# A change to a kernel

A Trainium2 kernel in raw Bass for eight cores. Each change is traced through the code before it is run; then its result is given, and at the end why.

## The inputs

From the reference program:

~~~python
D_MODEL = 1024
BATCH = 4
SEQ = 8192
DEPTH = 1
HEAD_DIM = 64
A_Q_HEADS = 8
A_KV_HEADS = 2
A_HALF_WINDOW = 128
B_HEADS = 8
B_PATTERNS = ((128, 1), (512, 4), (2048, 16))
D_FF = 2816
ROPE_THETA = 10000.0
NORM_EPS = 1e-6
FFN_RES_WEIGHT = 0.5
A_Q_W = A_Q_HEADS * HEAD_DIM
A_KV_W = A_KV_HEADS * HEAD_DIM
B_W = B_HEADS * HEAD_DIM
IN_W = A_Q_W + 2 * A_KV_W + 3 * B_W
MIX_W = A_Q_W + B_W
def setup_inputs(seed: int = 0) -> dict:
    key = jax.random.key(seed)
    ks = jax.random.split(key, 16)
    f32 = jnp.float32
    nrm = lambda k, shape, scale: jax.random.normal(k, shape, f32) * scale
    gain = lambda k: 1.0 + 0.02 * jax.random.normal(k, (DEPTH, D_MODEL), f32)
    x = jax.random.normal(ks[0], (BATCH, SEQ, D_MODEL), f32)
    offsets = jax.random.randint(ks[1], (BATCH, 1), 0, 4096, dtype=jnp.int32)
    positions = (jnp.arange(SEQ, dtype=jnp.int32)[None, :] + offsets).astype(jnp.int32)
    return {
        "x": x,
        "positions": positions,
        "norm_ffn1": gain(ks[2]),
        "w_gate1": nrm(ks[3], (DEPTH, D_MODEL, D_FF), D_MODEL ** -0.5),
        "w_up1": nrm(ks[4], (DEPTH, D_MODEL, D_FF), D_MODEL ** -0.5),
        "w_down1": nrm(ks[5], (DEPTH, D_FF, D_MODEL), D_FF ** -0.5),
        "norm_mix": gain(ks[6]),
        "w_in": nrm(ks[7], (DEPTH, D_MODEL, IN_W), D_MODEL ** -0.5),
        "a_sink": nrm(ks[8], (DEPTH, A_Q_HEADS), 0.5),
        "w_out": nrm(ks[9], (DEPTH, MIX_W, D_MODEL), MIX_W ** -0.5),
        "norm_ffn2": gain(ks[10]),
        "w_gate2": nrm(ks[11], (DEPTH, D_MODEL, D_FF), D_MODEL ** -0.5),
        "w_up2": nrm(ks[12], (DEPTH, D_MODEL, D_FF), D_MODEL ** -0.5),
        "w_down2": nrm(ks[13], (DEPTH, D_FF, D_MODEL), D_FF ** -0.5),
        "norm_final": 1.0 + 0.02 * jax.random.normal(ks[14], (D_MODEL,), f32),
    }
~~~

## The kernel

This version passes the check below. Parts that the changes do not touch are left out, as marked.

~~~python
import contextlib
import math
import numpy as np
import concourse.bass as bass
import concourse.mybir as mybir
from concourse.bass_utils import run_bass_kernel_spmd
F32 = mybir.dt.float32
BF16 = mybir.dt.bfloat16
I32 = mybir.dt.int32
ALU = mybir.AluOpType
AF = mybir.ActivationFunctionType
P = 128
DM = 1024
DFF = 2816
NFC = 22
NDC = 8
SEQ = 8192
BATCH = 4
OWN = 4096
LOC = 5120
TT = 512
EPS = 1e-6
INW = 2304
# ... lines 24 to 31 left out
NSUB2 = OWN // P
# ... lines 33 to 40 left out
VROW = 650
# ... lines 42 to 44 left out
class Arena:
    def __init__(self, off=0):
        self.off = off
    def get(self, nbytes):
        o = (self.off + 63) // 64 * 64
        self.off = o + nbytes
        assert self.off <= SB_BYTES, self.off
        return o
# ... lines 53 to 55 left out
    return dict(kind=kind, k=k, q=q, col=col, n=n, kn=kn, blk=blk, outs=outs)
# ... lines 57 to 60 left out
    def d1(jj, col, left, right, kn=P):
# ... lines 62 to 77 left out
    def d4(b, jj, col, left, right, kn=P):
# ... lines 79 to 85 left out
    def d16(a, b, which, col, kn=P):
# ... lines 87 to 132 left out
        one = [pc(1, 0, 0, 2), pc(-1, 384, 0, 0), pc(2, 512, 1, 3), pc(4, 896, 3, 3)]
        name = "A0"
    else:
        one = [pc(1, 0, 0, 2), pc(4, 384, 3, 3), pc(2, 512, 1, 3)]
        name = "A1"
    two = [pc(0, 0, 0, 1), pc(3, 256, 2, 3)]
# ... lines 139 to 142 left out
MASK_AT = {}
NMASK = 0
# ... lines 145 to 155 left out
    for si, su in enumerate(supers):
# ... lines 157 to 183 left out
def build_program():
    nc = bass.Bass("TRN2", target_bir_lowering=False)
    def din(name, shape, dt=F32):
        return nc.dram_tensor(name, shape, dt, kind="ExternalInput")
# ... lines 188 to 191 left out
    mask_d = din("masks", [P, NMASK])
    gains_d = din("gains", [4, DM])
    sink_d = din("a_sink", [1, 8])
# ... lines 195 to 202 left out
    out_d = nc.dram_tensor("out", [OWN, DM], F32, kind="ExternalOutput")
    x1_d = nc.dram_tensor("x1s", [LOC, DM], F32, kind="Internal")
    qk_d = nc.dram_tensor("qks", [NCH, P, LOC], BF16, kind="Internal")
# ... lines 206 to 212 stand in the diff
    wg2b_d = nc.dram_tensor("w_gate2_b", [DM, DFF], BF16, kind="Internal")
    wu2b_d = nc.dram_tensor("w_up2_b", [DM, DFF], BF16, kind="Internal")
    wd2b_d = nc.dram_tensor("w_down2_b", [DFF, DM], BF16, kind="Internal")
    SUPERS, BATCHES, LD_END = attention_table()
    with contextlib.ExitStack() as stack:
# ... lines 218 to 222 left out
        def A32(off, dims, p0=0, n=P):
            return bass.AP(big32, p0 * ROW32 + off // 4, [[ROW32, n]] + [list(d) for d in dims])
        def A16(off, dims, p0=0, n=P):
            return bass.AP(big16, p0 * ROW16 + off // 2, [[ROW16, n]] + [list(d) for d in dims])
        def AI(off, dims, p0=0, n=P):
            return bass.AP(bigi, p0 * ROW32 + off // 4, [[ROW32, n]] + [list(d) for d in dims])
        def PS32(bank, dims, off=0, p0=0, n=P):
            return bass.AP(ps32, p0 * 4096 + bank * 512 + off, [[4096, n]] + [list(d) for d in dims])
        def PS16(bank, dims, off=0, p0=0, n=P):
            return bass.AP(ps16, p0 * 8192 + bank * 1024 + off, [[8192, n]] + [list(d) for d in dims])
        def DR(t, off, dims):
            return bass.AP(t, off, [list(d) for d in dims])
        def sem(name):
            return stack.enter_context(nc.semaphore(name))
        base = Arena()
        o_ident = base.get(P * 2)
        o_small = base.get(1024)
        ident = A16(o_ident, [[1, P]])
# ... lines 241 to 243 left out
        def ffn_layout(tag, arena, wdr, gain_k, src_d, dst_d, n_tiles, final, weights=None):
# ... lines 245 to 255 left out
            F.hT = [arena.get(NDC * TT * 2) for _ in range(2)]
            F.act = arena.get(NFC * TT * 2)
            F.sg = arena.get(TT * 4)
# ... lines 259 to 264 stand in the diff
            F.s_xn = [sem(tag + "_xn%d" % i) for i in range(2)]
            F.s_xr = [sem(tag + "_xr%d" % i) for i in range(2)]
            F.s_st = [sem(tag + "_store%d" % i) for i in range(2)]
# ... lines 268 to 284 left out
        def order_norm(i, n_tiles, f):
            if i + 1 >= n_tiles:
                return None
            if f in (1, 6, 11, 16):
                return ((f - 1) // 5, 0)
            if f in (5, 10, 15, 20):
                return ((f - 5) // 5, 1)
            return None
        def pool_ffn_weights(e, F):
            for g in range(4):
                for (w_d, o_w) in ((F.wdr[0], F.wg), (F.wdr[1], F.wu)):
                    e.dma_start(out=A16(o_w + g * 704 * 2, [[DFF, NDC], [1, 704]]),
                                in_=DR(w_d, g * 704, [[DFF, P], [P * DFF, NDC], [1, 704]])).then_inc(F.s_w[g], 16)
            e.wait_ge(r_st, 48)
# ... lines 299 to 316 stand in the diff
                for f in range(NFC):
                    n = i * NFC + f
# ... lines 319 to 329 left out
                    for dc in range(NDC):
                        ins = e.matmul(out=PS32(2 + f % 2, [[1, TT]]), lhsT=A16(F.wu + (dc * DFF + f * P) * 2, [[1, P]]),
                                       rhs=A16(hT + dc * TT * 2, [[1, TT]]), start=(dc == 0), stop=(dc == NDC - 1))
# ... lines 333 to 339 stand in the diff
                for s in range(4):
                    for hf in range(2):
# ... lines 342 to 344 left out
                        for f in range(NFC):
                            ins = e.matmul(out=PS32(4 + m % 3, [[1, 512]]),
                                           lhsT=A16(F.act + (f * TT + s * P) * 2, [[1, P]]),
                                           rhs=A16(F.wd + (f * DM + hf * 512) * 2, [[1, 512]]),
                                           start=(f == 0), stop=(f == NFC - 1))
# ... lines 350 to 376 stand in the diff
                    e.wait_ge(F.s_g, n + 1)
                    if n:
                        e.wait_ge(F.s_a, n)
                    e.activation(out=A32(F.sg, [[1, TT]]), in_=PS32(f % 2, [[1, TT]]), func=AF.Silu).then_inc(F.s_sg, 1)
# ... lines 381 to 389 stand in the diff
                        ss = A32(o_small + 4 * (128 + k % 64), [[1, 1]])
                        e.wait_ge(F.s_r, 2 * k + 2)
                        e.activation(out=A16(F.junk, [[1, DM]]), in_=A32(F.xr[k % 2], [[1, DM]]), func=AF.Square,
# ... lines 393 to 411 stand in the diff
                    e.wait_ge(F.s_sg, n + 1)
                    e.wait_ge(F.s_u, n + 1)
                    e.tensor_tensor(out=A16(F.act + f * TT * 2, [[1, TT]]), in0=A32(F.sg, [[1, TT]]),
# ... lines 415 to 421 stand in the diff
                    e.wait_ge(F.s_xr[k % 2], 16 * (k // 2 + 1))
# ... lines 423 to 430 left out
                    if F.final:
                        ss = A32(o_small + 4 * (128 + k % 64), [[1, 1]])
                        xa = A32(xr, [[1, DM]])
                        e.wait_ge(F.s_frt, k + 1)
                        e.reciprocal(out=ss, in_=ss).then_inc(F.s_frc, 1)
                        e.wait_ge(F.s_frc, k + 1)
# ... lines 437 to 469 stand in the diff
                    k = i * 4 + s
                    if k >= 2:
# ... lines 472 to 477 stand in the diff
        o_invf = o_small + 4 * 250
# ... lines 479 to 481 left out
        r_st = sem("rope_store")
        def dve_rope(e):
            cnt = [0]
            def step(ins):
                cnt[0] += 1
                ins.then_inc(r_ang, 1)
            fl = lambda o: A32(o, [[1, RN]])
            e.wait_ge(r_in, 32)
            step(e.tensor_copy(fl(R_V), AI(R_M, [[1, RN]])))
            e.wait_ge(r_ang, 1)
            step(e.tensor_scalar(out=fl(R_ANG), in0=fl(R_V), scalar1=A32(o_invf, [[1, 1]]), scalar2=None, op0=ALU.mult))
            C1 = 6.28125
            C2 = 2 * math.pi - C1
            for shift in (0.0, math.pi / 2):
                e.wait_ge(r_ang, cnt[0])
                step(e.tensor_scalar(out=fl(R_V), in0=fl(R_ANG), scalar1=1.0 / (2 * math.pi),
                                     scalar2=0.5 + shift / (2 * math.pi), op0=ALU.mult, op1=ALU.add))
                e.wait_ge(r_ang, cnt[0])
                step(e.tensor_copy(AI(R_KI, [[1, RN]]), fl(R_V)))
                e.wait_ge(r_ang, cnt[0])
                step(e.tensor_copy(fl(R_V), AI(R_KI, [[1, RN]])))
                e.wait_ge(r_ang, cnt[0])
                if shift:
                    e.wait_ge(r_sin, 2)
                step(e.scalar_tensor_tensor(out=fl(R_U), in0=fl(R_V), scalar=-C1, in1=fl(R_ANG), op0=ALU.mult, op1=ALU.add))
                e.wait_ge(r_ang, cnt[0])
                step(e.scalar_tensor_tensor(out=fl(R_U), in0=fl(R_V), scalar=-C2, in1=fl(R_U), op0=ALU.mult, op1=ALU.add))
                e.wait_ge(r_ang, cnt[0])
                step(e.tensor_scalar(out=fl(R_M), in0=fl(R_U), scalar1=-math.pi - shift, scalar2=None, op0=ALU.is_lt))
                e.wait_ge(r_ang, cnt[0])
                step(e.scalar_tensor_tensor(out=fl(R_U), in0=fl(R_M), scalar=2 * math.pi, in1=fl(R_U), op0=ALU.mult, op1=ALU.add))
            assert cnt[0] == 16
        def act_rope(e):
            fl = lambda o: A32(o, [[1, RN]])
            e.wait_ge(r_ang, 9)
            e.activation(out=fl(R_SIN), in_=fl(R_U), func=AF.Sin, bias=0.0, scale=1.0).then_inc(r_sin, 1)
            e.activation(out=fl(R_NSIN), in_=fl(R_U), func=AF.Sin, bias=0.0, scale=-1.0).then_inc(r_sin, 1)
            e.wait_ge(r_ang, 16)
            e.activation(out=fl(R_COS), in_=fl(R_U), func=AF.Sin, bias=math.pi / 2, scale=1.0).then_inc(r_sin, 1)
# ... lines 521 to 523 left out
        def sp_rope_out(e):
# ... lines 525 to 530 stand in the diff
        CASTS = [(win_d, winb_d, INW, j, c_win) for j in range(8)] + [(wout_d, woutb_d, DM, j, c_wout) for j in range(8)]
# ... lines 532 to 542 stand in the diff
        o_sinT = ap.get(LOC * 4)
# ... lines 544 to 548 left out
        NR, NG, NV = 3, 4, 3
        ap = Arena(F1.act)
        o_tC = [ap.get(TT * 4) for _ in range(NR)]
        o_tS = [ap.get(TT * 4) for _ in range(NR)]
        o_stg = [ap.get(TT * 2) for _ in range(NG)]
        o_vrow = [ap.get(VROW * 2) for _ in range(NV)]
# ... lines 555 to 561 stand in the diff
        p_rc = sem("p_recip")
# ... lines 563 to 565 left out
        p_mm = sem("p_chunk")
        p_mul = sem("p_cos_mul")
        p_sm = sem("p_sin_mul")
        p_add = sem("p_rope_add")
# ... lines 570 to 573 left out
        p_one = sem("p_ones")
        p_st = [sem("p_v_store%d" % i) for i in range(NV)]
        p_qs = [sem("p_qk_store%d" % i) for i in range(NG)]
        SHUF = [(i + 16) % 32 for i in range(32)]
        CHUNKS = [TILE_CH.get(T, tuple(range(NCH))) for T in range(NT1)]
        CHUNK0 = [sum(len(c) for c in CHUNKS[:T]) for T in range(NT1 + 1)]
        NCHK = CHUNK0[NT1]
# ... lines 581 to 632 left out
        def act_proj(e):
            def stats(k):
                ss = A32(o_small + 4 * (64 + k), [[1, 1]])
                e.wait_ge(p_xa[k % 4], 16 * (k // 4 + 1))
                if k >= 2:
                    e.wait_ge(p_tr, k - 1)
                e.activation(out=A16(o_hb[k % 2], [[1, DM]]), in_=A32(o_xa[k % 4], [[1, DM]]), func=AF.Square,
                             scale=1.0 / 32.0, accum_out=ss).then_inc(p_sq, 1)
                e.wait_ge(p_sq, k + 1)
                e.activation(out=ss, in_=ss, func=AF.Sqrt, bias=EPS, scale=1.0).then_inc(p_rt, 1)
            def evac(k):
                T, s = k // 4, k % 4
                e.wait_ge(p_tr, k + 1)
                e.copy(out=A16(o_hT2[T % 2] + s * P * 2, [[TT, NDC], [1, P]]),
                       in_=PS16(7, [[P, NDC], [1, P]])).then_inc(p_hT, 1)
            e.wait_ge(F1.s_u, F1.n * NFC)
            e.wait_ge(c_win, 16 * 8)
# ... lines 650 to 665 stand in the diff
                    if i in tr_at(T):
# ... lines 667 to 682 left out
        def dve_p_norm(e, k):
            ss = A32(o_small + 4 * (64 + k), [[1, 1]])
            e.wait_ge(p_rt, k + 1)
            e.reciprocal(out=ss, in_=ss).then_inc(p_rc, 1)
            e.wait_ge(p_rc, k + 1)
            if k == 0:
                e.wait_ge(p_gain, 16)
# ... lines 690 to 697 stand in the diff
                    n = CHUNK0[T] + i
# ... lines 699 to 711 stand in the diff
                o, c, s = o_stg[n % NG], o_tC[n % NR], o_tS[n % NR]
                if ch in (4, 9, 10, 11, 12):
                    e.tensor_tensor(out=A16(o, [[1, TT]]), in0=A32(c, [[1, TT]]), in1=A32(s, [[1, TT]]),
                                    op=ALU.add).then_inc(p_add, 1)
# ... lines 716 to 733 stand in the diff
            if k >= 36:
                e.wait_ge(F1.s_st[k % 2], 16 * (k // 2 + 1))
            e.dma_start(out=A32(o_xa[k % 4], [[1, DM]]),
                        in_=DR(x1_d, k * P * DM, [[DM, P], [1, DM]])).then_inc(p_xa[k % 4], 16)
        def sp_proj_start(e):
# ... lines 739 to 742 left out
        def sp_proj(e):
            seq = [(T, ch) for T in range(NT1) for ch in CHUNKS[T]]
            def store(n):
                T, ch = seq[n]
                e.wait_ge(p_add, n + 1)
                e.dma_start(out=DR(qk_d, ch * P * LOC + T * TT, [[LOC, P], [1, TT]]),
# ... lines 749 to 754 stand in the diff
                    if i in norm_at(T) and T + 2 < NT1:
# ... lines 756 to 772 left out
        aa = Arena(F1.wg)
# ... lines 774 to 777 left out
        aa = Arena(F1.wd)
        o_msk = aa.get(NMASK * 2)
        o_QE = [aa.get(OWN * 2) for _ in range(2)]
        o_QO = [aa.get(OWN * 2) for _ in range(2)]
        assert aa.off <= F1.xn[0]
# ... lines 783 to 791 stand in the diff
        a_zq = sem("a_q_zeroed")
        a_zes = sem("a_sink_zeroed")
        a_sink_s = sem("a_sink")
# ... lines 795 to 797 left out
        a_lv1 = sem("a_vB_d1")
        a_lv4 = sem("a_vB_d4")
        a_lv16 = sem("a_vB_d16")
        a_lvA = sem("a_vA_load")
        a_S = sem("a_scores")
        a_E = sem("a_exp")
# ... lines 804 to 810 stand in the diff
        a_rb = sem("a_rden_spread")
        a_cm = sem("a_normalized")
# ... lines 813 to 815 left out
        LDS = [("B", 0, c) for c in range(4)] + [("A", 0, c) for c in range(4)] + [("B", 1, c) for c in range(4)]
# ... lines 817 to 819 left out
        def load_qk(e, ld):
# ... lines 821 to 828 left out
            if kind == "B":
                k0, nk = (1024, 4096) if hf else (0, 3072)
                e.dma_start(out=A16(o_K[sl], [[1, nk]]),
                            in_=DR(qk_d, (9 + c) * P * LOC + k0, [[LOC, P], [1, nk]])).then_inc(a_ld[sl], 16)
# ... lines 833 to 853 stand in the diff
                bt = BATCHES[i]
                su = bt["su"]
                sl = su["ld"] % 2
# ... lines 857 to 897 left out
            for i in range(NBAT + LAG):
                if i < NBAT:
                    scores(i)
                if i >= LAG:
                    if BATCHES[i - LAG]["first"]:
# ... lines 903 to 908 stand in the diff
                    e.wait_ge(a_O, i - NPT + 1)
                e.activation(out=A16(o_pT[i % NPT], [[1, bt["n"]]], n=bt["kn"]),
                             in_=PS32(2 * (i % 2), [[1, bt["n"]]], n=bt["kn"]), func=AF.Exp, scale=0.125).then_inc(a_E, 1)
# ... lines 912 to 915 left out
        def dve_attn(e):
            def evac(i):
                bt = BATCHES[i]
# ... lines 919 to 928 stand in the diff
                        h = su["c"] + 4 * su["odd"]
                        e.tensor_scalar(out=out, in0=PS32(4 + b, [[1, 512]], n=65), scalar1=A32(o_es + 4 * h, [[1, 1]], n=65),
                                        scalar2=None, op0=ALU.add).then_inc(a_ev, 1)
            def recip(s):
# ... lines 933 to 943 stand in the diff
                    e.wait_ge(a_E, i + 1)
                    for mi, (col, name, dims) in enumerate(bt["masks"]):
# ... lines 946 to 950 left out
                if 1 <= i <= NBAT and BATCHES[i - 1]["ends"]:
                    if BATCHES[i - 1]["su"]["i"] == 8 and BATCHES[i - 1]["tl"] == 0:
                        e.wait_ge(a_es, 1)
                    evac(i - 1)
# ... lines 955 to 963 stand in the diff
                    e.wait_ge(a_cs[s % 2], 16 * (s // 2))
                if su["kind"] == "B":
# ... lines 966 to 972 stand in the diff
                e.dma_start(out=DR(cat_d, (ch * P + 64 * su["odd"]) * OWN + su["hf"] * 2048, [[OWN, 64], [1, 2048]]),
# ... lines 974 to 997 stand in the diff
                if s >= 2:
                    e.wait_ge(a_cm, s - 1)
                e.dma_start(out=A32(o_RB[s % 2], [[1, 2048]], n=64),
                            in_=DR(rden_d, s * 2048, [[0, 64], [1, 2048]])).then_inc(a_rb, 16)
        def attn_done(e):
            for sl in range(2):
                e.wait_ge(a_cs[sl], 16 * (NSUP // 2))
# ... lines 1005 to 1015 stand in the diff
        o_mm = sem("o_proj")
        o_r = sem("o_resid")
        o_st = [sem("o_store%d" % i) for i in range(NX)]
# ... lines 1019 to 1021 left out
        def pe_out(e):
            e.wait_ge(o_wo_s, 16)
            for k in range(NSUB2):
# ... lines 1025 to 1027 left out
                for hh in range(2):
                    m = 2 * k + hh
                    if m >= 4:
                        e.wait_ge(o_r, m - 3)
                    for cc in range(NDC):
                        ins = e.matmul(out=PS32(m % 4, [[1, 512]]),
# ... lines 1034 to 1041 stand in the diff
                    e.wait_ge(o_mm, m + 1)
                    xh = A32(o_x[k % NX] + hh * 2048, [[1, 512]])
                    e.tensor_tensor(out=xh, in0=PS32(m % 4, [[1, 512]]), in1=xh, op=ALU.add).then_inc(o_r, 1)
        def pool_out(e):
            for k in range(NSUB2):
                e.wait_ge(o_r, 2 * k + 2)
                e.dma_start(out=x_rows(k), in_=A32(o_x[k % NX], [[1, DM]])).then_inc(o_st[k % NX], 16)
        def act_out(e):
            e.wait_ge(c_wout, 16 * 8)
# ... lines 1051 to 1056 stand in the diff
            for hf in range(2):
                e.dma_start(out=A16(F2.wd + hf * 11 * DM * 2, [[DM, 11], [1, DM]]),
                            in_=DR(F2.wdr[2], hf * 11 * P * DM, [[DM, P], [P * DM, 11], [1, DM]])).then_inc(F2.s_wd, 16)
        def sp_out(e):
# ... lines 1061 to 1068 left out
            for k in range(NX):
# ... lines 1070 to 1088 stand in the diff
            pe_attn(e)
            attn_done(e)
            pe_out(e)
# ... lines 1092 to 1108 stand in the diff
            attn_done(e)
# ... lines 1110 to 1113 left out
        def _(e):
            e.dma_start(out=A16(o_ident, [[1, P]]), in_=ident_d.ap()).then_inc(s_const, 16)
# ... lines 1116 to 1138 stand in the diff
    return nc
# ... lines 1140 to 1161 left out
    cols = []
# ... lines 1163 to 1186 left out
    ident = np.eye(P, dtype=np.float32)
# ... lines 1188 to 1202 left out
        b, hf = c // 2, c % 2
# ... lines 1204 to 1220 left out
        b, hf = c // 2, c % 2
# ... lines 1222 to 1227 left out
~~~

## The check

Each version is built for the chip and then run in the instruction-level simulator with its race detector on. The run must end, and the outputs must be finite and agree with the reference within bounds. A version can fail by a data race, a semaphore race, a deadlock, NaN or inf, wrong values, a read of memory that it has not written, or a refusal by the build. The simulator fills memory that was never written with NaN and refuses most reads of bytes that still belong to an earlier tile.

## Change 1, to the kernel above

~~~diff
--- before.py
+++ after.py
@@ -206,7 +206,7 @@
     v_d = nc.dram_tensor("vs", [LOC, VROW], BF16, kind="Internal")
     cat_d = nc.dram_tensor("cats", [8, P, OWN], BF16, kind="Internal")
     cs_d = nc.dram_tensor("ropes", [3, 32, LOC], F32, kind="Internal")
-    den_d = nc.dram_tensor("dens", [32, 2048], F32, kind="Internal")
+    rt_d = nc.dram_tensor("rope_tables", [2, P, LOC], F32, kind="Internal")
     rden_d = nc.dram_tensor("rdens", [32, 2048], F32, kind="Internal")
     winb_d = nc.dram_tensor("w_in_b", [DM, INW], BF16, kind="Internal")
     woutb_d = nc.dram_tensor("w_out_b", [DM, DM], BF16, kind="Internal")
@@ -259,6 +259,7 @@
             F.junk = arena.get(DM * 2)
             F.gain = arena.get(DM * 4)
             F.fgain = arena.get(DM * 4) if final else None
+            F.end = arena.off
             F.s_w = [sem(tag + "_gate_up_w%d" % g) for g in range(4)]
             F.s_wd = sem(tag + "_down_w")
             F.s_gain = sem(tag + "_gain")
@@ -299,18 +300,49 @@
             for hf in range(2):
                 e.dma_start(out=A16(F.wd + hf * 11 * DM * 2, [[DM, 11], [1, DM]]),
                             in_=DR(F.wdr[2], hf * 11 * P * DM, [[DM, P], [P * DM, 11], [1, DM]])).then_inc(F.s_wd, 16)
+        def ffn_transposes(e, F, k):
+            e.wait_ge(F.s_h, k + 1)
+            if k:
+                e.wait_ge(F.s_hT, k)
+            for dc in range(NDC):
+                ins = e.transpose(out=PS16(7, [[1, P]], off=dc * P), in_=A16(F.h[k % 2] + dc * P * 2, [[1, P]]),
+                                  identity=ident)
+            ins.then_inc(F.s_tr, 1)
+        def ffn_stats(e, F, k):
+            ss = A32(o_small + 4 * (k % 256), [[1, 1]])
+            e.wait_ge(F.s_xn[k % 2], 16 * (k // 2 + 1))
+            if k >= 2:
+                e.wait_ge(F.s_tr, k - 1)
+            e.activation(out=A16(F.h[k % 2], [[1, DM]]), in_=A32(F.xn[k % 2], [[1, DM]]), func=AF.Square, scale=1.0 / 32.0,
+                         accum_out=ss).then_inc(F.s_sq, 1)
+            e.wait_ge(F.s_sq, k + 1)
+            e.activation(out=ss, in_=ss, func=AF.Sqrt, bias=EPS, scale=1.0).then_inc(F.s_rt, 1)
+        def ffn_evac(e, F, k):
+            i, s = k // 4, k % 4
+            e.wait_ge(F.s_tr, k + 1)
+            e.copy(out=A16(F.hT[i % 2] + s * P * 2, [[TT, NDC], [1, P]]),
+                   in_=PS16(7, [[P, NDC], [1, P]])).then_inc(F.s_hT, 1)
+        def ffn_norm(e, F, k):
+            ss = A32(o_small + 4 * (k % 256), [[1, 1]])
+            if k == 0:
+                e.wait_ge(F.s_gain, 32 if F.final else 16)
+            e.wait_ge(F.s_rt, k + 1)
+            e.reciprocal(out=ss, in_=ss).then_inc(F.s_rc, 1)
+            e.wait_ge(F.s_rc, k + 1)
+            e.scalar_tensor_tensor(out=A16(F.h[k % 2], [[1, DM]]), in0=A32(F.xn[k % 2], [[1, DM]]), scalar=ss,
+                                   in1=A32(F.gain, [[1, DM]]), op0=ALU.mult, op1=ALU.mult).then_inc(F.s_h, 1)
+        def ffn_load_gain(e, F):
+            e.dma_start(out=A32(F.gain, [[1, DM]]), in_=DR(gains_d, F.gk * DM, [[0, P], [1, DM]])).then_inc(F.s_gain, 16)
+            if F.final:
+                e.dma_start(out=A32(F.fgain, [[1, DM]]), in_=DR(gains_d, 3 * DM, [[0, P], [1, DM]])).then_inc(F.s_gain, 16)
+        def ffn_load_xn(e, F, k):
+            if k >= 4 * F.n:
+                return
+            if k >= 2:
+                e.wait_ge(F.s_h, k - 1)
+            e.dma_start(out=A32(F.xn[k % 2], [[1, DM]]),
+                        in_=DR(F.src, k * P * DM, [[DM, P], [1, DM]])).then_inc(F.s_xn[k % 2], 16)
         def pe_ffn(e, F, tail=None):
-            def transposes(i, s):
-                k = i * 4 + s
-                e.wait_ge(F.s_h, k + 1)
-                if k:
-                    e.wait_ge(F.s_hT, k)
-                for dc in range(NDC):
-                    ins = e.transpose(out=PS16(7, [[1, P]], off=dc * P), in_=A16(F.h[k % 2] + dc * P * 2, [[1, P]]),
-                                      identity=ident)
-                ins.then_inc(F.s_tr, 1)
-            for s in range(4):
-                transposes(0, s)
             for i in range(F.n):
                 hT = F.hT[i % 2]
                 e.wait_ge(F.s_hT, 4 * i + 4)
@@ -333,7 +365,7 @@
                     ins.then_inc(F.s_u, 1)
                     o = order_norm(i, F.n, f)
                     if o is not None and o[1] == 1:
-                        transposes(i + 1, o[0])
+                        ffn_transposes(e, F, (i + 1) * 4 + o[0])
                 if i == 0:
                     e.wait_ge(F.s_wd, 32)
                 e.wait_ge(F.s_a, (i + 1) * NFC)
@@ -350,27 +382,7 @@
                         ins.then_inc(F.s_d, 1)
                     if tail is not None and i == F.n - 1:
                         tail(s)
-        def act_ffn(e, F, rope=None):
-            def stats(k):
-                x = A32(F.xn[k % 2], [[1, DM]])
-                ss = A32(o_small + 4 * (k % 256), [[1, 1]])
-                e.wait_ge(F.s_xn[k % 2], 16 * (k // 2 + 1))
-                if k >= 2:
-                    e.wait_ge(F.s_tr, k - 1)
-                e.activation(out=A16(F.h[k % 2], [[1, DM]]), in_=x, func=AF.Square, scale=1.0 / 32.0,
-                             accum_out=ss).then_inc(F.s_sq, 1)
-                e.wait_ge(F.s_sq, k + 1)
-                e.activation(out=ss, in_=ss, func=AF.Sqrt, bias=EPS, scale=1.0).then_inc(F.s_rt, 1)
-            def evac(k):
-                i, s = k // 4, k % 4
-                e.wait_ge(F.s_tr, k + 1)
-                e.copy(out=A16(F.hT[i % 2] + s * P * 2, [[TT, NDC], [1, P]]),
-                       in_=PS16(7, [[P, NDC], [1, P]])).then_inc(F.s_hT, 1)
-            for s in range(4):
-                stats(s)
-                evac(s)
-            if rope is not None:
-                rope(e)
+        def act_ffn(e, F):
             for i in range(F.n):
                 for f in range(NFC):
                     n = i * NFC + f
@@ -381,9 +393,9 @@
                     o = order_norm(i, F.n, f)
                     if o is not None:
                         if o[1] == 0:
-                            stats((i + 1) * 4 + o[0])
+                            ffn_stats(e, F, (i + 1) * 4 + o[0])
                         else:
-                            evac((i + 1) * 4 + o[0])
+                            ffn_evac(e, F, (i + 1) * 4 + o[0])
                 if F.final:
                     for s in range(4):
                         k = i * 4 + s
@@ -393,19 +405,7 @@
                                      scale=1.0 / 32.0, accum_out=ss).then_inc(F.s_fsq, 1)
                         e.wait_ge(F.s_fsq, k + 1)
                         e.activation(out=ss, in_=ss, func=AF.Sqrt, bias=EPS, scale=1.0).then_inc(F.s_frt, 1)
-        def dve_ffn(e, F, rope=None, tail=None):
-            def norm(k):
-                ss = A32(o_small + 4 * (k % 256), [[1, 1]])
-                e.wait_ge(F.s_rt, k + 1)
-                e.reciprocal(out=ss, in_=ss).then_inc(F.s_rc, 1)
-                e.wait_ge(F.s_rc, k + 1)
-                e.scalar_tensor_tensor(out=A16(F.h[k % 2], [[1, DM]]), in0=A32(F.xn[k % 2], [[1, DM]]), scalar=ss,
-                                       in1=A32(F.gain, [[1, DM]]), op0=ALU.mult, op1=ALU.mult).then_inc(F.s_h, 1)
-            e.wait_ge(F.s_gain, 32 if F.final else 16)
-            for s in range(4):
-                norm(s)
-            if rope is not None:
-                rope(e)
+        def dve_ffn(e, F, tail=None):
             for i in range(F.n):
                 for f in range(NFC):
                     n = i * NFC + f
@@ -415,7 +415,7 @@
                                     in1=PS32(2 + f % 2, [[1, TT]]), op=ALU.mult).then_inc(F.s_a, 1)
                     o = order_norm(i, F.n, f)
                     if o is not None and o[1] == 0:
-                        norm((i + 1) * 4 + o[0])
+                        ffn_norm(e, F, (i + 1) * 4 + o[0])
                 for s in range(4):
                     k = i * 4 + s
                     xr = F.xr[k % 2]
@@ -437,33 +437,23 @@
                         e.scalar_tensor_tensor(out=xa, in0=xa, scalar=ss, in1=A32(F.fgain, [[1, DM]]), op0=ALU.mult,
                                                op1=ALU.mult).then_inc(F.s_fo, 1)
         def pool_ffn(e, F, casts=None):
-            for k in range(4 * F.n):
-                if F.final:
-                    e.wait_ge(F.s_fo, k + 1)
-                else:
-                    e.wait_ge(F.s_r, 2 * k + 2)
-                e.dma_start(out=DR(F.dst, k * P * DM, [[DM, P], [1, DM]]),
-                            in_=A32(F.xr[k % 2], [[1, DM]])).then_inc(F.s_st[k % 2], 16)
+            for i in range(F.n):
                 if casts is not None:
-                    casts(k)
-        def sp_ffn(e, F, rope=None, tail=None):
-            def load_xn(k):
-                if k >= 2:
-                    e.wait_ge(F.s_h, k - 1)
-                e.dma_start(out=A32(F.xn[k % 2], [[1, DM]]),
-                            in_=DR(F.src, k * P * DM, [[DM, P], [1, DM]])).then_inc(F.s_xn[k % 2], 16)
-            e.dma_start(out=A32(F.gain, [[1, DM]]), in_=DR(gains_d, F.gk * DM, [[0, P], [1, DM]])).then_inc(F.s_gain, 16)
-            if F.final:
-                e.dma_start(out=A32(F.fgain, [[1, DM]]), in_=DR(gains_d, 3 * DM, [[0, P], [1, DM]])).then_inc(F.s_gain, 16)
-            for s in range(4):
-                load_xn(s)
-            if rope is not None:
-                rope(e)
+                    casts(i)
+                for s in range(4):
+                    k = 4 * i + s
+                    if F.final:
+                        e.wait_ge(F.s_fo, k + 1)
+                    else:
+                        e.wait_ge(F.s_r, 2 * k + 2)
+                    e.dma_start(out=DR(F.dst, k * P * DM, [[DM, P], [1, DM]]),
+                                in_=A32(F.xr[k % 2], [[1, DM]])).then_inc(F.s_st[k % 2], 16)
+        def sp_ffn(e, F, tail=None, third=None):
             for i in range(F.n):
-                for f in range(NFC):
-                    o = order_norm(i, F.n, f)
-                    if o is not None and o[1] == 0:
-                        load_xn((i + 1) * 4 + o[0])
+                if third is not None and i == 2:
+                    third(e)
+                for k in range(4 * (i + 1) + 2, 4 * (i + 2) + 2):
+                    ffn_load_xn(e, F, k)
                 for s in range(4):
                     if tail is not None and i == F.n - 1 and s == 2:
                         tail(e)
@@ -472,6 +462,7 @@
                         e.wait_ge(F.s_st[k % 2], 16 * (k // 2))
                     e.dma_start(out=A32(F.xr[k % 2], [[1, DM]]),
                                 in_=DR(F.src, k * P * DM, [[DM, P], [1, DM]])).then_inc(F.s_xr[k % 2], 16)
+        NHB = 3
         F1 = ffn_layout("f1", Arena(base.off), (wg1_d, wu1_d, wd1_d), 0, x_d, x1_d, NT1, False)
         RN = 1280
         R_M, R_ANG, R_V, R_KI, R_U, R_SIN, R_NSIN, R_COS = [F1.wd + i * RN * 4 for i in range(8)]
@@ -525,6 +516,14 @@
             for i, (o, need) in enumerate(((R_COS, 3), (R_NSIN, 2), (R_SIN, 2))):
                 e.wait_ge(r_sin, need)
                 e.dma_start(out=DR(cs_d, i * 32 * LOC, [[RN, 4], [LOC, 32], [1, RN]]), in_=A32(o, [[1, RN]])).then_inc(r_st, 16)
+        r_rep = sem("rope_spread")
+        def sp_rope_spread(e):
+            e.wait_ge(r_st, 48)
+            for q in range(8):
+                j, f = q // 2 % 2, q % 2
+                for i, row in ((0, 16 * j), (1, (1 + f) * 32 + 16 * j)):
+                    e.dma_start(out=DR(rt_d, (i * P + 16 * q) * LOC, [[LOC, 16], [1, LOC]]),
+                                in_=DR(cs_d, row * LOC, [[LOC, 16], [1, LOC]])).then_inc(r_rep, 16)
         c_win = sem("cast_w_in")
         c_wout = sem("cast_w_out")
         c_w2 = sem("cast_ffn2_w")
@@ -532,11 +531,13 @@
         CASTS += [(w, wb, DFF, j, c_w2) for j in range(8) for w, wb in ((wg2_d, wg2b_d), (wu2_d, wu2b_d))]
         CASTS += [(wd2_d, wd2b_d, DM, j, c_w2) for j in range(22)]
         def pool_casts(e):
-            def after(k):
-                for (w, wb, cols, j, s) in CASTS[2 * k:2 * k + 2]:
-                    e.dma_start(out=DR(wb, j * P * cols, [[cols, P], [1, cols]]),
-                                in_=DR(w, j * P * cols, [[cols, P], [1, cols]])).then_inc(s, 16)
-            return after
+            def during(i):
+                if i:
+                    for j, (w, wb, cols, r, s) in enumerate(CASTS[6 * (i - 1):6 * i]):
+                        e.wait_ge(F1.s_a, i * NFC + 3 * j + 2)
+                        e.dma_start(out=DR(wb, r * P * cols, [[cols, P], [1, cols]]),
+                                    in_=DR(w, r * P * cols, [[cols, P], [1, cols]])).then_inc(s, 16)
+            return during
         ap = Arena(F1.wg)
         o_win = ap.get(NDC * INW * 2)
         o_cosT = ap.get(LOC * 4)
@@ -555,7 +556,9 @@
         assert ap.off <= F1.sg
         p_win = sem("p_win")
         p_gain = sem("p_gain")
-        p_tab = sem("p_tables")
+        p_tab = sem("p_tables_first")
+        p_tab2 = sem("p_tables_rest")
+        p_shf = sem("p_shuffled")
         p_xa = [sem("p_xa%d" % i) for i in range(4)]
         p_sq = sem("p_sumsq")
         p_rt = sem("p_root")
@@ -650,16 +653,15 @@
             for hf in range(2):
                 e.dma_start(out=A16(o_win + hf * 4 * INW * 2, [[INW, 4], [1, INW]]),
                             in_=DR(winb_d, hf * 4 * P * INW, [[INW, P], [P * INW, 4], [1, INW]])).then_inc(p_win, 16)
-            e.wait_ge(r_st, 48)
-            for q in range(8):
-                j, f = q // 2 % 2, q % 2
-                e.dma_start(out=A32(o_cosT, [[1, LOC]], p0=16 * q, n=16),
-                            in_=DR(cs_d, 16 * j * LOC, [[LOC, 16], [1, LOC]])).then_inc(p_tab, 16)
-                e.dma_start(out=A32(o_sinT, [[1, LOC]], p0=16 * q, n=16),
-                            in_=DR(cs_d, ((1 + f) * 32 + 16 * j) * LOC, [[LOC, 16], [1, LOC]])).then_inc(p_tab, 16)
+            e.wait_ge(r_rep, 16 * 16)
+            for i, o in enumerate((o_cosT, o_sinT)):
+                e.dma_start(out=A32(o, [[1, 2 * TT]]), in_=DR(rt_d, i * P * LOC, [[LOC, P], [1, 2 * TT]])).then_inc(p_tab, 16)
             for s in range(4):
                 stats(s)
                 evac(s)
+            for i, o in enumerate((o_cosT, o_sinT)):
+                e.dma_start(out=A32(o + 2 * TT * 4, [[1, LOC - 2 * TT]]),
+                            in_=DR(rt_d, i * P * LOC + 2 * TT, [[LOC, P], [1, LOC - 2 * TT]])).then_inc(p_tab2, 16)
             stats(4)
             for T in range(NT1):
                 for i in range(len(CHUNKS[T])):
@@ -690,8 +692,10 @@
             e.scalar_tensor_tensor(out=A16(o_hb[k % 2], [[1, DM]]), in0=A32(o_xa[k % 4], [[1, DM]]), scalar=ss,
                                    in1=A32(o_gmix, [[1, DM]]), op0=ALU.mult, op1=ALU.mult).then_inc(p_h, 1)
         def dve_proj(e):
-            e.wait_ge(p_tab, 16 * 16)
+            e.wait_ge(p_tab, 32)
             for T in range(NT1):
+                if T == 2:
+                    e.wait_ge(p_tab2, 32)
                 for i, ch in enumerate(CHUNKS[T]):
                     if i in norm_at(T):
                         dve_p_norm(e, 4 * (T + 1) + norm_at(T)[i])
@@ -699,13 +703,19 @@
                     e.wait_ge(p_mm, n + 1)
                     if n >= NR:
                         e.wait_ge(p_add, n - NR + 1)
-                    e.stream_shuffle(out=A32(o_tS[n % NR], [[1, TT]]), in_=PS32(n % 4, [[1, TT]]), mask=SHUF)
+                    t = A32(o_tS[n % NR], [[1, TT]])
+                    e.stream_shuffle(out=t, in_=PS32(n % 4, [[1, TT]]), mask=SHUF).then_inc(p_shf, 1)
                     e.tensor_tensor(out=A32(o_tC[n % NR], [[1, TT]]), in0=PS32(n % 4, [[1, TT]]),
                                     in1=A32(o_cosT + T * TT * 4, [[1, TT]]), op=ALU.mult).then_inc(p_mul, 1)
+                    e.wait_ge(p_shf, n + 1)
+                    e.tensor_tensor(out=t, in0=t, in1=A32(o_sinT + T * TT * 4, [[1, TT]]), op=ALU.mult).then_inc(p_sm, 1)
         def pool_proj(e):
             seq = [(T, ch) for T in range(NT1) for ch in CHUNKS[T]]
-            def add(n):
-                T, ch = seq[n]
+            e.wait_ge(p_mm, 1)
+            for sl in range(NV):
+                e.memset(A16(o_vrow[sl] + 64 * 2, [[65, 10], [1, 1]]), 1.0).then_inc(p_one, 1)
+            e.memset(A32(o_es, [[1, 8]]), 0.0).then_inc(a_zes, 1)
+            for n, (T, ch) in enumerate(seq):
                 e.wait_ge(p_sm, n + 1)
                 if n >= NG:
                     e.wait_ge(p_qs[n % NG], 16 * (n // NG))
@@ -716,18 +726,10 @@
                 else:
                     e.tensor_tensor(out=A16(o, [[1, 32], [32, 4], [128, 4]]), in0=A32(c, [[16, 32], [4, 4], [1, 4]]),
                                     in1=A32(s, [[16, 32], [4, 4], [1, 4]]), op=ALU.add).then_inc(p_add, 1)
-            e.wait_ge(p_mm, 1)
-            for sl in range(NV):
-                e.memset(A16(o_vrow[sl] + 64 * 2, [[65, 10], [1, 1]]), 1.0).then_inc(p_one, 1)
-            e.wait_ge(p_tab, 16 * 16)
-            for n in range(NCHK):
-                T, ch = seq[n]
-                e.wait_ge(p_mul, n + 1)
-                t = A32(o_tS[n % NR], [[1, TT]])
-                e.tensor_tensor(out=t, in0=t, in1=A32(o_sinT + T * TT * 4, [[1, TT]]), op=ALU.mult).then_inc(p_sm, 1)
-                if n:
-                    add(n - 1)
-            add(NCHK - 1)
+                if n == 8:
+                    e.dma_start(out=A16(o_msk, [[1, NMASK]]), in_=mask_d.ap()).then_inc(a_mask, 16)
+                if n in (104, 105, 106, 107):
+                    e.memset(A16((o_QE + o_QO)[n - 104], [[1, OWN]]), 0.0).then_inc(a_zq, 1)
         def sp_xa(e, k):
             if k >= 4:
                 e.wait_ge(p_h, k - 3)
@@ -749,6 +751,8 @@
                             in_=A16(o_stg[n % NG], [[1, TT]])).then_inc(p_qs[n % NG], 16)
             for s in range(4):
                 sp_xa(e, 4 + s)
+            e.wait_ge(a_zes, 1)
+            e.dma_start(out=A32(o_es, [[1, 8]], p0=64, n=1), in_=sink_d.ap()).then_inc(a_sink_s, 16)
             for T in range(NT1):
                 for i in range(len(CHUNKS[T])):
                     n = CHUNK0[T] + i
@@ -783,9 +787,10 @@
         aa = Arena(F1.xn[0])
         o_K = [aa.get(4096 * 2) for _ in range(2)]
         o_pT = [aa.get(1024 * 2) for _ in range(NPT)]
-        o_HB = [aa.get(2048 * 4) for _ in range(2)]
+        o_HB = [aa.get(2048 * 4) for _ in range(NHB)]
         o_RB = [aa.get(2048 * 4) for _ in range(2)]
         o_CT = [aa.get(2048 * 2) for _ in range(2)]
+        assert aa.off >= F1.end
         o_es = aa.get(8 * 4)
         o_RD = [aa.get(16 * 4) for _ in range(2)]
         a_mask = sem("a_masks")
@@ -804,7 +809,6 @@
         a_M = sem("a_masked")
         a_O = sem("a_pv")
         a_ev = sem("a_out_copied")
-        a_dst = sem("a_den_store")
         a_rdl = sem("a_den_load")
         a_rd = sem("a_den_recip")
         a_rst = sem("a_rden_store")
@@ -833,21 +837,27 @@
         def vblocks(e, blk, nblk, blk_step, tok, tok_step, blk_tok, s, n=P):
             e.dma_start(out=A16(o_vB + blk * VW * 2, [[blk_step * VW, nblk], [1, VW]], n=n),
                         in_=DR(v_d, tok * VROW, [[tok_step * VROW, n], [blk_tok * VROW, nblk], [1, VW]])).then_inc(s, 16)
-        def load_v(e, hf):
-            if hf == 0:
-                vblocks(e, 1, 16, 1, 64, 1, 128, a_lv1)
-                vblocks(e, 0, 1, 1, 0, 1, 128, a_lv1, n=64)
+        def load_v(e, hf, kinds):
+            if "d1" in kinds:
+                if hf:
+                    vblocks(e, 0, 17, 1, 1984, 1, 128, a_lv1)
+                else:
+                    vblocks(e, 1, 16, 1, 64, 1, 128, a_lv1)
+                    vblocks(e, 0, 1, 1, 0, 1, 128, a_lv1, n=64)
+            if "d4" in kinds:
                 for b in range(4):
-                    vblocks(e, 17 + 5 * b + 1, 4, 1, 256 + b, 4, 512, a_lv4)
-                vblocks(e, 17, 4, 5, 0, 4, 1, a_lv4, n=64)
-                vblocks(e, 38, 16, 2, 1024, 16, 1, a_lv16)
-                vblocks(e, 37, 16, 2, 0, 16, 1, a_lv16, n=64)
-            else:
-                vblocks(e, 0, 17, 1, 1984, 1, 128, a_lv1)
-                for b in range(4):
-                    vblocks(e, 17 + 5 * b, 5, 1, 1792 + b, 4, 512, a_lv4)
-                vblocks(e, 38, 16, 2, 3072, 16, 1, a_lv16)
-                vblocks(e, 37, 16, 2, 1024, 16, 1, a_lv16)
+                    if hf:
+                        vblocks(e, 17 + 5 * b, 5, 1, 1792 + b, 4, 512, a_lv4)
+                    else:
+                        vblocks(e, 17 + 5 * b + 1, 4, 1, 256 + b, 4, 512, a_lv4)
+                if not hf:
+                    vblocks(e, 17, 4, 5, 0, 4, 1, a_lv4, n=64)
+            if "d16" in kinds:
+                vblocks(e, 38, 16, 2, 3072 if hf else 1024, 16, 1, a_lv16)
+                if hf:
+                    vblocks(e, 37, 16, 2, 1024, 16, 1, a_lv16)
+                else:
+                    vblocks(e, 37, 16, 2, 0, 16, 1, a_lv16, n=64)
         V_CNT = {0: {"d1": 32, "d4": 80, "d16": 32}, 1: {"d1": 48, "d4": 144, "d16": 64}}
         def pe_attn(e):
             def scores(i):
@@ -903,6 +913,7 @@
                         touched = set()
                     values(i - LAG)
         def act_attn(e):
+            load_v(e, 0, ("d4", "d16"))
             for i, bt in enumerate(BATCHES):
                 e.wait_ge(a_S, i + 1)
                 if i >= NPT:
@@ -919,10 +930,10 @@
                 su = bt["su"]
                 s = su["i"]
                 e.wait_ge(a_O, i + 1)
-                if s >= 2:
-                    e.wait_ge(a_cm, s - 1)
+                if s >= NHB:
+                    e.wait_ge(a_cm, s - NHB + 1)
                 for b in bt["ends"]:
-                    out = A32(o_HB[s % 2] + b * 2048, [[1, 512]], n=65)
+                    out = A32(o_HB[s % NHB] + b * 2048, [[1, 512]], n=65)
                     if su["kind"] == "B":
                         e.tensor_copy(out, PS32(4 + b, [[1, 512]], n=65)).then_inc(a_ev, 1)
                     else:
@@ -933,11 +944,10 @@
                 e.wait_ge(a_rdl, 16 * (s + 1))
                 rd = A32(o_RD[s % 2], [[1, 16]])
                 e.reciprocal(out=rd, in_=rd).then_inc(a_rd, 1)
-            e.memset(A32(o_es, [[1, 8]]), 0.0).then_inc(a_zes, 1)
             e.wait_ge(a_mask, 16)
             due = {}
             for su in SUPERS:
-                due[su["end"] + 6] = su["i"]
+                due[su["end"] + 5] = su["i"]
             for i in range(NBAT + 8):
                 if i < NBAT:
                     bt = BATCHES[i]
@@ -955,9 +965,6 @@
                 if i in due:
                     recip(due[i])
         def pool_attn(e):
-            for sl in range(2):
-                e.memset(A16(o_QE[sl], [[1, OWN]], p0=64, n=64), 0.0).then_inc(a_zq, 1)
-                e.memset(A16(o_QO[sl], [[1, OWN]], p0=0, n=64), 0.0).then_inc(a_zq, 1)
             for s, su in enumerate(SUPERS):
                 e.wait_ge(a_rb, 16 * (s + 1))
                 if s >= 2:
@@ -966,7 +973,7 @@
                     dims, out = [[1, 2048]], [[1, 2048]]
                 else:
                     dims, out = [[512, 4], [32, 16], [1, 32]], [[32, 4], [P, 16], [1, 32]]
-                e.tensor_tensor(out=A16(o_CT[s % 2], out, n=64), in0=A32(o_HB[s % 2], dims, n=64),
+                e.tensor_tensor(out=A16(o_CT[s % 2], out, n=64), in0=A32(o_HB[s % NHB], dims, n=64),
                                 in1=A32(o_RB[s % 2], dims, n=64), op=ALU.mult).then_inc(a_cm, 1)
                 ch = su["c"] + (0 if su["kind"] == "A" else 4)
                 e.wait_ge(a_cm, s + 1)
@@ -974,24 +981,20 @@
                             in_=A16(o_CT[s % 2], [[1, 2048]], n=64)).then_inc(a_cs[s % 2], 16)
         def sp_attn(e):
             load_qk(e, 0)
-            load_v(e, 0)
+            load_v(e, 0, ("d1",))
             load_qk(e, 1)
             e.dma_start(out=A16(o_kA, [[1, 33 * P]]), in_=DR(qk_d, 4 * P * LOC, [[LOC, P], [1, 33 * P]])).then_inc(a_lkA, 16)
             e.dma_start(out=A16(o_vA, [[130, 33], [1, 130]]),
                         in_=DR(v_d, VW, [[VROW, P], [P * VROW, 33], [1, 130]])).then_inc(a_lvA, 16)
-            e.wait_ge(a_zes, 1)
-            e.dma_start(out=A32(o_es, [[1, 8]], p0=64, n=1), in_=sink_d.ap()).then_inc(a_sink_s, 16)
             for s, su in enumerate(SUPERS):
                 e.wait_ge(a_ev, su["ev"])
-                e.dma_start(out=DR(den_d, s * 2048, [[2048, 1], [1, 2048]]),
-                            in_=A32(o_HB[s % 2], [[1, 2048]], p0=64, n=1)).then_inc(a_dst, 16)
-                e.wait_ge(a_dst, 16 * (s + 1))
-                e.dma_start(out=A32(o_RD[s % 2], [[1, 16]]), in_=DR(den_d, s * 2048, [[16, P], [1, 16]])).then_inc(a_rdl, 16)
+                e.dma_start(out=A32(o_RD[s % 2], [[1, 16]]),
+                            in_=A32(o_HB[s % NHB], [[16, P], [1, 16]], p0=64, n=1)).then_inc(a_rdl, 16)
                 if su["end"] == LD_END[su["ld"]] and su["ld"] + 2 < len(LDS):
                     e.wait_ge(a_O, su["end"])
                     load_qk(e, su["ld"] + 2)
                 if s == 7:
-                    load_v(e, 1)
+                    load_v(e, 1, ("d1", "d4", "d16"))
                 e.wait_ge(a_rd, s + 1)
                 e.dma_start(out=DR(rden_d, s * 2048, [[16, P], [1, 16]]), in_=A32(o_RD[s % 2], [[1, 16]])).then_inc(a_rst, 16)
                 e.wait_ge(a_rst, 16 * (s + 1))
@@ -1005,11 +1008,14 @@
         ar2 = Arena(base.off)
         w2 = (ar2.get(NDC * DFF * 2), ar2.get(NDC * DFF * 2), ar2.get(NFC * DM * 2))
         F2 = ffn_layout("f2", Arena(ar2.off), (wg2b_d, wu2b_d, wd2b_d), 2, x1_d, out_d, NT2, True, weights=w2)
-        ao = Arena(ar2.off)
-        NCB, NX = 3, 4
+        ao = Arena(F2.wd)
+        NCB, NX = 3, 5
         o_wo = ao.get(NDC * DM * 2)
         o_cat = [ao.get(NDC * 512 * 2) for _ in range(NCB)]
-        o_x = [ao.get(DM * 4) for _ in range(NX)]
+        assert ao.off <= ar2.off
+        o_x = [F2.act + i * DM * 4 for i in range(NX)]
+        assert o_x[-1] + DM * 4 <= F2.sg
+        FIRST_AT = {22: 0, 24: 1, 26: 2, 28: 3}
         o_wo_s = sem("o_wout")
         o_cl = [sem("o_cat_load%d" % i) for i in range(NCB)]
         o_xl = [sem("o_x_load%d" % i) for i in range(NX)]
@@ -1034,8 +1040,13 @@
                                        lhsT=A16(o_cat[g % NCB] + (cc * 512 + (k % 4) * P) * 2, [[1, P]]),
                                        rhs=A16(o_wo + (cc * DM + hh * 512) * 2, [[1, 512]]), start=(cc == 0), stop=(cc == NDC - 1))
                     ins.then_inc(o_mm, 1)
+                if k in FIRST_AT:
+                    ffn_transposes(e, F2, FIRST_AT[k])
+            e.wait_ge(o_r, 2 * NSUB2)
         def dve_out(e):
             for k in range(NSUB2):
+                if k in FIRST_AT:
+                    ffn_norm(e, F2, FIRST_AT[k])
                 e.wait_ge(o_xl[k % NX], 16 * (k // NX + 1))
                 for hh in range(2):
                     m = 2 * k + hh
@@ -1051,6 +1062,11 @@
             e.dma_start(out=A16(o_wo, [[DM, NDC], [1, DM]]), in_=DR(woutb_d, 0, [[DM, P], [P * DM, NDC], [1, DM]])).then_inc(o_wo_s, 16)
             e.wait_ge(c_w2, 16 * 38)
             for g in range(4):
+                if g == 1:
+                    for k in range(4):
+                        ffn_stats(e, F2, k)
+                        ffn_evac(e, F2, k)
+                e.wait_ge(o_mm, (24, 48, 58, 64)[g])
                 for (w_d, o_w) in ((F2.wdr[0], F2.wg), (F2.wdr[1], F2.wu)):
                     e.dma_start(out=A16(o_w + g * 704 * 2, [[DFF, NDC], [1, 704]]),
                                 in_=DR(w_d, g * 704, [[DFF, P], [P * DFF, NDC], [1, 704]])).then_inc(F2.s_w[g], 16)
@@ -1070,19 +1086,29 @@
                 load_x(k)
             for g in range(1, NCB):
                 load_cat(g)
+            ffn_load_gain(e, F2)
             for k in range(NSUB2):
                 if k + NX < NSUB2:
                     load_x(k + NX)
+                if k == 17:
+                    for sl in range(NX):
+                        e.wait_ge(o_st[sl], 16 * len(range(sl, 16, NX)))
+                    for j in range(2):
+                        ffn_load_xn(e, F2, j)
+                if k in FIRST_AT:
+                    ffn_load_xn(e, F2, 2 + FIRST_AT[k])
                 if k % 4 == 3 and k // 4 + NCB < 8:
                     e.wait_ge(o_mm, 2 * k + 2)
                     load_cat(k // 4 + NCB)
         def out_done(e):
             for sl in range(NX):
-                e.wait_ge(o_st[sl], 16 * (NSUB2 // NX))
+                e.wait_ge(o_st[sl], 16 * len(range(sl, NSUB2, NX)))
         block = stack.enter_context(nc.Block())
         @block.tensor
         def _(e):
             e.wait_ge(s_const, 16)
+            for s in range(4):
+                ffn_transposes(e, F1, s)
             pe_ffn(e, F1, tail=lambda s: pe_p_transposes(e, s))
             pe_proj(e)
             proj_done(e)
@@ -1092,17 +1118,23 @@
             pe_ffn(e, F2)
         @block.scalar
         def _(e):
-            act_ffn(e, F1, rope=act_rope)
+            for s in range(4):
+                ffn_stats(e, F1, s)
+                ffn_evac(e, F1, s)
+            act_rope(e)
+            act_ffn(e, F1)
             act_proj(e)
             proj_done(e)
             act_attn(e)
             attn_done(e)
             act_out(e)
-            out_done(e)
             act_ffn(e, F2)
         @block.vector
         def _(e):
-            dve_ffn(e, F1, rope=dve_rope, tail=lambda s: dve_p_norm(e, s))
+            for s in range(4):
+                ffn_norm(e, F1, s)
+            dve_rope(e)
+            dve_ffn(e, F1, tail=lambda s: dve_p_norm(e, s))
             dve_proj(e)
             proj_done(e)
             dve_attn(e)
@@ -1116,23 +1148,26 @@
             pool_ffn_weights(e, F1)
             pool_ffn(e, F1, casts=pool_casts(e))
             pool_proj(e)
-            e.dma_start(out=A16(o_msk, [[1, NMASK]]), in_=mask_d.ap()).then_inc(a_mask, 16)
             proj_done(e)
             pool_attn(e)
             attn_done(e)
             pool_out(e)
-            out_done(e)
             pool_ffn(e, F2)
         @block.sync
         def _(e):
             sp_rope_in(e)
-            sp_ffn(e, F1, rope=sp_rope_out, tail=sp_proj_start)
+            ffn_load_gain(e, F1)
+            for k in range(6):
+                ffn_load_xn(e, F1, k)
+            sp_rope_out(e)
+            sp_ffn(e, F1, tail=sp_proj_start, third=sp_rope_spread)
             sp_proj(e)
             proj_done(e)
             sp_attn(e)
             attn_done(e)
             sp_out(e)
-            out_done(e)
+            for k in range(NX):
+                e.wait_ge(o_st[k], 16 * len(range(k, NSUB2, NX)))
             sp_ffn(e, F2)
             for sl in range(2):
                 e.wait_ge(F2.s_st[sl], 16 * 2 * F2.n)
~~~

### Trace

1. The hunks in order.
- `den_d` goes; `rt_d` [2,128,5120] comes.
- `F.end` is recorded.
- The F1/F2 norm pieces (stats, norm, transposes, evac, gain load, xn load) become free functions. Bank 7, `F.h` and `F.xn` are unchanged.
- `pool_ffn` issues casts per tile; `sp_ffn` loads xn two subtiles ahead and takes a `third` hook.
- `sp_rope_spread` fills `rt_d` with `r_rep`.
- The rope tables load as two parts, `p_tab` and `p_tab2`.
- The sin multiply moves from Pool to Vector, with new `p_shf`.
- The mask load, zeroing of QE/QO and `o_es`, and the sink load move into the projection.
- `o_HB` gets three slots; part of `load_v` moves to Scalar; the denominator goes SBUF to SBUF.
- `o_wo`/`o_cat` move to `F2.wd` and five `o_x` to `F2.act`. The first four F2 norms run inside the out-projection.
- Several `out_done` calls go.

2. F1 start. SP loads gain, then xn 0..5. `ffn_load_xn(4)` waits `s_h >= 3` and `(5)` waits 4; Vector issues norms 0..3 before `dve_rope`, so these are met before `sp_rope_out`. At i=0 SP takes k=6..9: load 6 needs `s_h >= 5` (norm 4, f=1) and load 9 needs 8 (norm 7, f=16). None of those norms needs an xr load. At i=8, k=34..37 exist; at i=9, 38 and 39, whose norms run in tile 8, would come too late if the range were `4*(i+1)`. The range starts at 4(i+1)+2, so i=8 gives 38..41.

3. Correction to step 2: with i=8 the range is 38..41, so 38 and 39 are loaded in tile 8 and 40, 41 return. Norm 39 is at f=16 of tile 8, so the load precedes its use.

4. Casts. `CASTS[6*(i-1):6*i]` for i=1..9 gives 54 entries, and 8+8+16+22 = 54. The waits are `i*NFC+3*j+2`, at most 22i+17, inside tile i. Can Pool block tile i? Tile i's gate work needs tile i-1's residual adds, whose stores Pool issued before. `s_a` in tile i needs no xr. No cycle.

5. Rope spread. q gives j=q//2%2, f=q%2; the source rows 16j and (1+f)*32+16j match the removed loads. Sixteen DMAs give 256, and Scalar waits `r_rep, 16 * 16`. It also waits all `F1.s_u` before overwriting wg/wu. The first part holds columns 0..1023, enough for T=0,1; Vector waits `p_tab2` 32 at T==2. Scalar issues that second load after four evacs that PE's tail feeds, none of which needs T=2.

6. Vector projection. Chunk n: shuffle writes tS[n%3] after `p_add >= n-2`; the cos multiply increments `p_mul`; `p_shf >= n+1` guards the same-engine read that the Trainium skill's VectorE page calls unsafe without a wait; then `p_sm`. Pool now waits only `p_sm` of Vector's semaphores, but also reads tC. Is tC complete? The multiply into tC precedes the sin multiply on one strict FIFO queue, so the later increment covers it. n=0, n=60 and the last n behave alike. All operands are SBUF for Pool, and PSUM is read only by Vector.

7. Moved Pool work. `o_msk` is at `F1.wd`; at n==8, `p_sm >= 9` follows `p_mm`, and PE has left F1's down matmuls. Zeroing occurs at n=104..107. Eight own tiles of 13 chunks make 104; the halo tiles must carry at least keys 9..12 to column 5120, twice, so the count exceeds 107, `TILE_CH` itself being left out. Does QE/QO overlap projection buffers? Lines 544 to 548 are left out. The xa, hb and first hT2 buffers are written while the last down matmuls still read wd, so they cannot lie there; the rest stays unseen.

8. Memset order is now QE0, QE1, QO0, QO1. Any wait in `load_qk` is unseen. SP reaches it after `proj_done`; the last qk stores need `p_add` 108 and up, issued on Pool behind all four memsets, and an instruction completes only when all eight cores do. A partial count would therefore still be ordered.

9. `o_es`. `assert aa.off >= F1.end` puts it beyond every F1 buffer, so an early memset meets nothing. SP waits `a_zes` after `sp_xa(4..7)`; Pool gives it after `p_mm >= 1`, which needs tile 0's x rows, the gain, the rope spread and the weights. Those of them that SP loads or spreads it has issued before this wait. K, HB, RB and CT take 65536 bytes plus 2048 per NPT; a total cannot be formed without NPT and SB_BYTES.

10. Attention loads. First half: d1 2 DMAs = 32, d4 4+1 = 80, d16 2 = 32. Second: 16, 64, 32, giving 48, 144, 64. These match `V_CNT`. Scalar's loads follow `proj_done`. The second-half loads follow `a_ev` of super 7, behind PE's first-half waits.

11. Denominators. The source is [1,128,16] at partition 64 and the destination [128,16]; both hold 2048 elements. The source steps inside its partition in later dims, which the SBUF page allows. `cs_d`'s store already pairs [4,32,RN] with [128,RN], so unequal shapes build. RD[s%2] is reused after `a_rst` of s-1. HB[s%3]: evac of s=3 waits `a_cm >= 1`, and that multiply follows `a_rb`, hence the row-64 read. Recip at end+5 waits `a_rdl`, which follows evacs queued on Vector earlier.

12. Out-projection space. wo 16384 + 3*8192 = 40960 <= 45056. o_x 20480 <= 22528. F2.xn, h, hT and gain are separate. `F2.wd` is refilled after `o_mm >= 64`, meaning every read of wo and cat is done. Who protects `F2.act`? Vector writes it; its `out_done` lies among unseen lines 1110 to 1113, but the function is retained and changed.

13. Early norms. SP at k=17 waits counts 4,3,3,3,3, that is stores 0..15, then loads xn 0,1. Scalar passes `o_mm >= 24`, runs stats 0. Vector at k=22 runs norm 0, PE at k=22 transposes after its matmuls, Scalar evacs. SP at k=22 first does `load_x(27)`, needing store 22, hence norm 0, already fed; then xn 2 (`s_h >= 1`). At k=26, `load_x(31)` needs norm 2, whose xn came at k=22. Norm 3 at 28 uses xn 3 from k=24. At k=26 and 28, xn 4 and 5 wait `s_h` 3 and 4. No ring closes.

14. PSUM. The out-projection uses banks 0..3, transposes bank 7. PE ends with `o_r >= 64`, so F2's matmuls do not meet Vector's reads. SP keeps its own full store wait before xr loads; Pool and Scalar touch neither o_x nor x1 rows unsafely.

15. Weighing. No printed line yields a fault. The riskiest new access is the F2 xn read of x1 during the out-projection, closed by `e.wait_ge(o_st[sl], 16 * len(range(sl, 16, NX)))`. Remaining doubt sits in unseen layout lines and the space for the third HB slot. A pass is forecast.

Verdict before the run: it passes the check (chance of passing: 83 in 100).

### Result

The version passed the check. It also gave the right result on a Trainium2 chip.

## Why change 1 passed

A near version failed with a data race:

~~~text
RaceCondition: Serialization hazard (Pool instruction with Q7 core 4 writing SBUF partitions 64-79 then Pool instruction with Q7 core 0 writing SBUF partitions 64-79): the earlier instruction is Pool instruction #219 and engine Pool is only synchronized with Pool instructions through #216 when the current instruction issues; two Q7 cores both reading, or both writing, the same 16 SBUF partitions at the same time can corrupt data and hang the Pool engine (seen on trn2 hardware). Make the Pool engine wait for the earlier instruction's completion before it issues the current one.
Earlier instruction:
[cut]
~~~

From that version to this one:

~~~diff
--- before.py
+++ after.py
@@ -449,6 +449,8 @@
                     e.dma_start(out=DR(F.dst, k * P * DM, [[DM, P], [1, DM]]),
                                 in_=A32(F.xr[k % 2], [[1, DM]])).then_inc(F.s_st[k % 2], 16)
-        def sp_ffn(e, F, tail=None):
+        def sp_ffn(e, F, tail=None, third=None):
             for i in range(F.n):
+                if third is not None and i == 2:
+                    third(e)
                 for k in range(4 * (i + 1) + 2, 4 * (i + 2) + 2):
                     ffn_load_xn(e, F, k)
@@ -517,4 +519,5 @@
         r_rep = sem("rope_spread")
         def sp_rope_spread(e):
+            e.wait_ge(r_st, 48)
             for q in range(8):
                 j, f = q // 2 % 2, q % 2
@@ -726,8 +729,6 @@
                 if n == 8:
                     e.dma_start(out=A16(o_msk, [[1, NMASK]]), in_=mask_d.ap()).then_inc(a_mask, 16)
-                if n in (104, 105):
-                    sl = n - 104
-                    e.memset(A16(o_QE[sl], [[1, OWN]], p0=64, n=64), 0.0).then_inc(a_zq, 1)
-                    e.memset(A16(o_QO[sl], [[1, OWN]], p0=0, n=64), 0.0).then_inc(a_zq, 1)
+                if n in (104, 105, 106, 107):
+                    e.memset(A16((o_QE + o_QO)[n - 104], [[1, OWN]]), 0.0).then_inc(a_zq, 1)
         def sp_xa(e, k):
             if k >= 4:
@@ -1160,7 +1161,5 @@
                 ffn_load_xn(e, F1, k)
             sp_rope_out(e)
-            e.wait_ge(r_st, 48)
-            sp_rope_spread(e)
-            sp_ffn(e, F1, tail=sp_proj_start)
+            sp_ffn(e, F1, tail=sp_proj_start, third=sp_rope_spread)
             sp_proj(e)
             proj_done(e)
~~~

The easiest place to break is the zeroing moved into `pool_proj`. It now sits between the rope adds, which cover all 128 partitions from start 0, with no Pool wait between an add and the memset behind it.

The GPSIMD page of the Trainium skill says consecutive Pool instructions do not hold the Q7 cores back from one another. The message gives the deciding rule: two cores writing the same 16 partitions at once can corrupt data and hang the engine. A Pool instruction counts its cores from its operand's start partition.

In the near version `A16(o_QE[sl], [[1, OWN]], p0=64, n=64)` put core 0 on partitions 64-79, where an add uses core 4. The message names exactly core 4, then core 0, on 64-79. The pair is likely the add of chunk 104 and the QE memset after it; the ids' lines are cut.

`e.memset(A16((o_QE + o_QO)[n - 104], [[1, OWN]]), 0.0)` starts at 0 and spans 128 partitions, so each core keeps the same 16 partitions as in the adds. In the earlier passing kernel the `p0=64` memsets stood in `pool_attn`, behind `proj_done(e)`, whose body is not printed.

The trace in hindsight. The forecast was right. Steps 7 and 8 examined the moved memsets for buffers and counts, but no step asked which Q7 core serves which partitions, so the decisive risk stayed open.

Step 2, "at i=8, k=34..37", is false: `range(4 * (i + 1) + 2, 4 * (i + 2) + 2)` gives 38..41, as step 3 corrects. Step 8, "need `p_add` 108 and up, issued on Pool behind all four memsets", is false: the add of n=107 raises `p_add` to 108 before the fourth memset, so the first count behind all four is 109.

Steps 7, 8 and 12 lean on left-out lines. Step 6 leans on the strict FIFO queue, not on the pipe emptying, which the VectorE page denies is a visibility fence. Its "PSUM is read only by Vector" is false as worded: Scalar's `evac` in `act_proj` reads `PS16(7, [[P, NDC], [1, P]])`. The pass settles the buffer overlap and space doubts for the checker.

To carry over. when Pool instructions on a sub-range of partitions are moved between full-width ones, compare start partitions: without a wait or an explicit drain between them, each group of 16 partitions that both read, or both write, must belong to the same Q7 core in both.
